# A change to a kernel

A Trainium2 kernel in raw Bass. Each change is traced through the code before it is run; then its result is given, and at the end why.

## The inputs

From the reference program:

~~~python
D_MODEL = 1024
BATCH = 1
SEQ = 512
DEPTH = 1
CHUNK = 64
N_MEM = 256
EPS = 1e-6
A_HEADS = 16
A_KV_HEADS = 2
A_HEAD_DIM = 64
A_GROUP = A_HEADS // A_KV_HEADS
WINDOW = 128
WIN_CHUNKS = WINDOW // CHUNK
KEY_SPAN = WIN_CHUNKS * CHUNK
REL_BUCKETS = 32
REL_MAX_DIST = WINDOW
X_HEADS = 4
X_HEAD_DIM = 128
POOL_WINDOWS = (2, 4, 8, 16)
POOL_GROUPS = len(POOL_WINDOWS)
POOL_GROUP_DIM = 128
POOL_WIDTH = POOL_GROUPS * POOL_GROUP_DIM
N_BRANCH = 3
D_FF = -(-8 * D_MODEL // 768) * 256
A_Q = A_HEADS * A_HEAD_DIM
A_KV = A_KV_HEADS * A_HEAD_DIM
X_Q = X_HEADS * X_HEAD_DIM
IN_COLS = A_Q + 2 * A_KV + X_Q + POOL_WIDTH + N_BRANCH * D_MODEL
kernel_name = "hybrid_swa_sink_pool_memxattn_block"
_drawn_inputs = setup_inputs
def setup_inputs(seed: int = 0) -> dict:
    key = jax.random.key(seed)
    ks = jax.random.split(key, 24)
    f32 = jnp.float32
    def nrm(k, shape, fan_in):
        return jax.random.normal(k, shape, f32) * (fan_in ** -0.5)
    def gain(k, shape):
        return jnp.ones(shape, f32) + 0.02 * jax.random.normal(k, shape, f32)
    L = DEPTH
    return {
        "x": jax.random.normal(ks[0], (BATCH, SEQ, D_MODEL), f32),
        "mem": jax.random.normal(ks[1], (BATCH, N_MEM, D_MODEL), f32),
        "norm_mix_pre": gain(ks[2], (L, D_MODEL)),
        "norm_mix_post": gain(ks[3], (L, D_MODEL)),
        "norm_mem": gain(ks[4], (L, D_MODEL)),
        "w_in": nrm(ks[5], (L, D_MODEL, IN_COLS), D_MODEL),
        "rel_bias": 0.1 * jax.random.normal(ks[6], (REL_BUCKETS, A_HEADS), f32),
        "attn_sinks": 0.5 * jax.random.normal(ks[7], (L, A_HEADS), f32),
        "w_mem_kv": nrm(ks[8], (L, D_MODEL, 2 * X_Q), D_MODEL),
        "w_pool_map": nrm(ks[9], (L, POOL_GROUPS, POOL_GROUP_DIM, POOL_GROUP_DIM), POOL_GROUP_DIM),
        "pool_scale": gain(ks[10], (L, POOL_WIDTH)),
        "w_branch_a": nrm(ks[11], (L, A_Q, D_MODEL), A_Q),
        "w_branch_x": nrm(ks[12], (L, X_Q, D_MODEL), X_Q),
        "w_branch_p": nrm(ks[13], (L, POOL_WIDTH, D_MODEL), POOL_WIDTH),
        "w_out": nrm(ks[14], (L, D_MODEL, D_MODEL), D_MODEL),
        "norm_ffn_pre": gain(ks[15], (L, D_MODEL)),
        "norm_ffn_post": gain(ks[16], (L, D_MODEL)),
        "w_ffn_gate": nrm(ks[17], (L, D_MODEL, D_FF), D_MODEL),
        "w_ffn_up": nrm(ks[18], (L, D_MODEL, D_FF), D_MODEL),
        "w_ffn_down": nrm(ks[19], (L, D_FF, D_MODEL), D_FF),
    }
def setup_inputs(seed=0):
    import zlib
    import numpy as np
    out = dict(_drawn_inputs(seed))
    spreads = {}
    factors = {'norm_mix_pre': 3.073,
     'norm_mix_post': 3.653,
     'norm_mem': 8.0,
     'rel_bias': 14.997,
     'attn_sinks': 64.0,
     'pool_scale': 9.841,
     'norm_ffn_pre': 3.447,
     'norm_ffn_post': 51.976}
    for name, (base, spread) in spreads.items():
        noise = np.random.default_rng([zlib.crc32(name.encode()), seed]).standard_normal(out[name].shape)
        drawn = base * np.exp(spread * noise) if base else spread * noise
        out[name] = __import__('jax').numpy.asarray(drawn.astype(out[name].dtype))
    for name, factor in factors.items():
        out[name] = (out[name] * factor).astype(out[name].dtype)
    return out
~~~

## The kernel

This version passes the check below. Parts that the changes do not touch are left out, as marked.

~~~python
import math
from contextlib import ExitStack
import numpy as np
import concourse.bass as bass
from concourse import mybir
F32 = mybir.dt.float32
F32R = mybir.dt.float32r
BF16 = mybir.dt.bfloat16
ALU = mybir.AluOpType
ACT = mybir.ActivationFunctionType
AX_X = mybir.AxisListType.X
P = 128
SEQ, D, N_MEM = 512, 1024, 256
TT, MT, KT = SEQ // P, N_MEM // P, D // P
CHUNK = 64
NC_ = SEQ // CHUNK
A_HEADS, HD, GROUPS = 16, 64, 2
KEYS = 2 * CHUNK
X_HEADS = 4
POOL_WINDOWS = (2, 4, 8, 16)
PAD = 16
# ... lines 22 to 30 left out
PIN_COL = QX_COL + X_HEADS * P
GATE_COL = PIN_COL + 4 * P
A_UNITS = GROUPS * NC_ // 2
X_UNITS = X_HEADS
# ... lines 35 to 52 left out
    large = exact + (np.log(np.maximum(n, 1) / exact) / np.log(KEYS / exact) * (nb - exact)).astype(np.int32)
    ids = (rel > 0) * nb + np.where(n < exact, n, np.minimum(large, nb - 1))
    cuts = [0] + [i for i in range(1, len(ids)) if ids[i] != ids[i - 1]] + [len(ids)]
    return [(a, b, int(ids[a])) for a, b in zip(cuts, cuts[1:])]
def products():
# ... lines 58 to 64 stand in the diff
    steps += [[("pin", g)] for g in range(4)]
    def gates(jp):
        return [[("gate", 6 * jp + 2 * b + i)] for b in range(3) for i in range(2)]
    def merge(jp):
        a = [[("a", 2 * jp)], [("a", 2 * jp + 1)]]
        return a + [[("p", j), ("x", j)] for j in (2 * jp, 2 * jp + 1)]
    steps += gates(0) + gates(1)
    steps += merge(0) + gates(2) + merge(1) + gates(3) + merge(2) + merge(3)
    steps[MEM_SUM].append(("mem_sum", 0))
    steps[MEM_SUM + 2].append(("mem_scale", 0))
    first = steps.index([("pin", 0)])
    for g in range(4):
        steps[first + 3 + 2 * g].append(("map", g))
    n = len(steps)
    stream = [("step", s) for s in range(n)]
    for c, at in ((1, n - 2), (0, n - 6)):
        stream[at:at] = [("out", 2 * c), ("out", 2 * c + 1)]
    stream += [("out", k) for k in range(4, KT)]
    stream += [("ffn", e) for e in range(4)]
    stream += [("down", k) for k in range(FT)]
    return steps, stream
def encoder_block(nc, x, x_t, mem_t, g_mix_pre, g_mix_post, g_mem, w_in, rel_bias, sinks, w_mem_kv, w_pool_map,
                  pool_scale, w_branch_a, w_branch_x, w_branch_p, w_out, g_ffn_pre, g_ffn_post,
                  w_gate, w_up, w_down, out):
    steps, stream = plan()
    NS = len(steps)
    tiles = [t for s in steps for t in s]
    tile_no = {t: n for n, t in enumerate(tiles)}
    step_end = np.cumsum([len(s) for s in steps]).tolist()
    at_stream = {g: n for n, g in enumerate(stream)}
    UNIT0 = steps.index([("q", 5)])
    copied_kinds = ("mem", "k", "v", "q", "qx", "pin", "gate")
    copied_no, merged_no = {}, {}
    for t in tiles:
        d = copied_no if t[0] in copied_kinds else merged_no
# ... lines 100 to 102 left out
    def row_bcast(v, n=D):
        return ap(v, 0, [[0, P], [1, n]])
    BASE = 16512
    def sb(name, kb, shape, dt=F32):
        return nc.alloc_sbuf_tensor_at(name, shape, dt, offset=BASE + int(kb * KB))
    raw = [sb(f"raw{i}", 8 * i, [P, 2, 1024]) for i in range(2)]
    narrow_at = [16, 24, 32, 196]
    w_hi = [sb(f"w_hi{i}", a, [P, 8, P], F32R) for i, a in enumerate(narrow_at)]
    w_lo = [sb(f"w_lo{i}", a + 4, [P, 8, P], F32R) for i, a in enumerate(narrow_at)]
    hT_hi, hT_lo = sb("hT_hi", 40, [P, KT, SEQ], F32R), sb("hT_lo", 56, [P, KT, SEQ], F32R)
    memT_hi, memT_lo = sb("memT_hi", 72, [P, KT, N_MEM], F32R), sb("memT_lo", 80, [P, KT, N_MEM], F32R)
    gates = sb("gates", 72, [P, 12, SEQ])
    k_dup = sb("k_dup", 96, [P, GROUPS, CHUNK + SEQ])
    v_c = sb("v_c", 100.5, [P, NC_, P])
    raw_early = sb("raw_early", 104.5, [P, 2, 1024])
    bias = sb("bias", 104.5, [P, GROUPS, 4, KEYS])
    mv = sb("mv", 108.5, [P, MT, X_HEADS, P])
# ... lines 120 to 122 left out
    mrg_hi, mrg_lo = sb("mrg_hi", 96, [P, KT, SEQ], F32R), sb("mrg_lo", 112, [P, KT, SEQ], F32R)
    oa_hi, oa_lo = sb("oa_hi", 128, [P, 8, SEQ], F32R), sb("oa_lo", 144, [P, 8, SEQ], F32R)
    xT_in = sb("xT_in", 128, [P, KT, SEQ])
    x_in = sb("x_in", 128, [P, TT, D])
    memT_in = sb("memT_in", 144, [P, KT, N_MEM])
    square0 = sb("square0", 152, [P, D])
    mem_sq = sb("mem_sq", 160, [P, KT, N_MEM])
    diag = sb("diag", 168, [P, MT, P])
    x_diag = sb("x_diag", 170, [P, TT, P])
    x_rows = [sb("x_row", 116.5, [P, SEQ]), sb("x_row_late", 202, [P, SEQ])]
# ... lines 133 to 139 stand in the diff
    qx = sb("qx", 192, [P, X_HEADS, SEQ])
    mk = sb("mk", 200, [P, X_HEADS, N_MEM])
    mixed = [sb(f"mixed{i}", 192 + 2 * i, [P, SEQ]) for i in range(2)]
    part = sb("part", 200, [P, SEQ])
    out_at = [40, 48, 56, 64, 72, 80, 88, 196]
    wo_hi = [sb(f"wo_hi{k}", a, [P, D], F32R) for k, a in enumerate(out_at)]
    wo_lo = [sb(f"wo_lo{k}", a + 4, [P, D], F32R) for k, a in enumerate(out_at)]
    x1 = sb("x1", 128, [P, TT, D])
    g_post_b = sb("g_post_b", 144, [P, D])
    h2 = {}
    for i, b in enumerate(("B11", "B21", "B12", "B22")):
        h2[b] = [sb(f"{b}_{part}", 148 + 8 * i + 4 * m, [P, 4, 2 * P], F32R) for m, part in enumerate(("hi", "lo"))]
    for i, b in enumerate(("T1", "T2", "T3", "T4")):
        h2[b] = [sb(f"{b}_{part}", 40 + 8 * i + 4 * m, [P, 4, 2 * P], F32R) for m, part in enumerate(("hi", "lo"))]
    y = [sb(f"y{i}", 180 + 4 * i, [P, D]) for i in range(2)]
    g_ffn_pre_b = sb("g_ffn_pre_b", 188, [P, D])
    f = sb("f", 84, [P, FT, SEQ])
    plain = {b: sb(f"{b}_f32", 112 + 4 * i, [P, 4, 2 * P]) for i, b in enumerate(("B11", "B21", "B12", "B22"))}
    plain |= {b: sb(f"{b}_f32", 96 + 4 * i, [P, 4, 2 * P]) for i, b in enumerate(("T1", "T2", "T3", "T4"))}
    sums = [sb("sum_odd", 180, [P, 4, 2 * P]), sb("sum_even", 184, [P, 4, 2 * P])]
    op_at = [72, 76, 80, 16, 20, 24, 28]
    op_slot = [[sb(f"op{i}_{part}", a, [P, 4, 2 * P], F32R) for a, part in zip(at, ("hi", "lo"))]
               for i, at in enumerate(((72, 76), (80, 192), (16, 20), (24, 28)))]
    up_out, gate_out = sb("up_out", 32, [P, 2, SEQ]), sb("gate_out", 36, [P, 2, SEQ])
    kept = {u: sb(u, 196 + 2 * n, [P, 2, 2 * P]) for n, u in enumerate(("U1", "U2", "U3"))}
    y_post = [sb(f"y_post{i}", 32 + 4 * i, [P, D]) for i in range(2)]
    down_at = [180, 188, 148, 156, 48, 40, 56, 64, 172]
    ND = len(down_at)
    wd_hi = [sb(f"wd_hi{k}", a, [P, D], F32R) for k, a in enumerate(down_at)]
# ... lines 169 to 175 left out
    ident = sb("ident", 206, [P, P])
# ... lines 177 to 190 left out
    rstd = small("rstd", [P, 20])
# ... lines 192 to 199 left out
    NORM_X, NORM_MIX, NORM_POST, NORM_MEM = 0, TT, 3 * TT, 4 * TT
    norm_parts = [1] * NORM_MIX + [2, 1] * TT + [2] * TT
    norm_part = [sum(norm_parts[:n]) for n in range(len(norm_parts))]
    with ExitStack() as ctx:
        pair = [ctx.enter_context(nc.psum_tensor(f"pair{i}", [P, 2, SEQ], F32)) for i in range(4)]
        def bk(i):
            return pair[i // 2][:, i % 2, :]
        def row_bank(t, h):
            return bk(2 * PAIR_OF[t] + h)
# ... lines 209 to 211 left out
        for n, t in enumerate(tiles):
            step = next(i for i, end in enumerate(step_end) if n < end)
            free = 3 if UNIT0 - 2 <= step <= UNIT0 + 2 * UNITS + 1 else 4
            last = {b: m for m, b in enumerate(bank_of)}
            b = min(range(free), key=lambda i: last.get(i, -1))
            bank_of.append(b)
            bank_before[n] = last.get(b)
        last_in_o_bank = max(n for n, b in enumerate(bank_of) if b == O_BANK and n < step_end[UNIT0])
        first_in_o_bank = min(n for n, b in enumerate(bank_of) if b == O_BANK and n >= step_end[UNIT0])
# ... lines 221 to 227 stand in the diff
        x_diag_ready, x_scaled, x_row_ready = (sem(n) for n in ("x_diag_ready", "x_scaled", "x_row_ready"))
        x_again = [sem(f"x_again{i}") for i in range(TT)]
        gain_loaded = {n: sem(f"gain_{n}") for n in ("mem", "pre", "post", "ffn_pre", "ffn_post")}
        rel_loaded, rel_built, rel_saved, bias_loaded = (sem(n) for n in ("rel_loaded", "rel_built", "rel_saved", "bias_loaded"))
        smalls_loaded = sem("smalls_loaded")
        consts_ready, pads_ready, warmed = sem("consts_ready"), sem("pads_ready"), sem("warmed")
        ones_ready = sem("ones_ready")
        pool_chain, vec_chain = sem("pool_chain"), sem("vec_chain")
        weights_hi, weights_split = sem("weights_hi"), sem("weights_split")
        half_in, half_hi, half_split = sem("half_in"), sem("half_hi"), sem("half_split")
        mem_hi_done, mem_split = sem("mem_hi_done"), sem("mem_split")
        mem_squared, mem_summed, mem_rstd_ready, diag_ready = (sem(n) for n in ("mem_squared", "mem_summed", "mem_rstd_ready", "diag_ready"))
        squares_summed, rstd_ready = sem("squares_summed"), sem("rstd_ready")
        rows_normed, rows_turned, turned_hi, turned_split = (sem(n) for n in ("rows_normed", "rows_turned", "turned_hi", "turned_split"))
# ... lines 242 to 247 stand in the diff
        out_full, rows_gained, x1_ready = sem("out_full"), sem("rows_gained"), sem("x1_ready")
        ffn_full, silu_ready, f_ready, f_hi_done, f_split = (sem(n) for n in ("ffn_full", "silu_ready", "f_ready", "f_hi_done", "f_split"))
        plain_ready, t_hi_done, t_split = sem("plain_ready"), sem("t_hi_done"), sem("t_split")
        block_in = {b: sem(f"{b}_in") for b in ("A11", "A12", "A21", "A22")}
        sums_ready = sem("sums_ready")
        ops_hi, ops_split, product_done = sem("ops_hi"), sem("ops_split"), sem("product_done")
        kept_ready, blocks_out, silu_done = sem("kept_ready"), sem("blocks_out"), sem("silu_done")
        down_used, down_full, result_ready, stored = (sem(n) for n in ("down_used", "down_full", "result_ready", "stored"))
# ... lines 256 to 260 left out
        def chunk_halves(first):
# ... lines 262 to 267 left out
            else:
                t, i = steps[n][0]
                if t == "p":
                    return [v[:, :, P * i:P * i + 2 * P] for v in (wp_v, wx_v)]
                if t == "mem":
# ... lines 273 to 275 left out
                elif t == "gate":
                    v, col = w_in_v, GATE_COL + D * (i % 6 // 2) + 2 * P * (i // 6)
# ... lines 278 to 282 left out
        def raw_view(s):
            r = raw_of(s // 2)
            if stream[s][0] in ("out", "down"):
                return r[:, s % 2, :]
            return r[:, :, :].rearrange("p a (k c) -> p (a k) c", c=2 * P)[:, :, P * (s % 2):P * (s % 2) + P]
        def split_at(s):
            kind, n = stream[s]
            if kind == "step":
                return w_hi[n % 3][:, :, :], w_lo[n % 3][:, :, :]
            if kind == "ffn":
                return w_hi[n % 4][:, :, :], w_lo[n % 4][:, :, :]
            if kind == "out":
                return wo_hi[n][:, :], wo_lo[n][:, :]
            return wd_hi[n % ND][:, :], wd_lo[n % ND][:, :]
# ... lines 297 to 303 stand in the diff
                eng.wait_ge(tile_full, len(tiles))
                eng.wait_ge(mrg_split, KT)
            elif kind == "ffn" and n < 3:
                eng.wait_ge(tile_full, len(tiles))
            elif kind == "ffn" and n == 3:
                eng.wait_ge(out_full, TT)
            elif kind == "down" and n < 2:
                if n == 0:
                    eng.wait_ge(ops_split, OPS * PAIRS)
                else:
                    eng.wait_ge(product_done, OPS * (PAIRS - 1) + 6)
            elif kind == "down" and n < ND:
                eng.wait_ge(product_done, OPS * (PAIRS - 1) + n - 1)
# ... lines 317 to 323 stand in the diff
            elif s % 2 == 0:
                eng.wait_ge(raw_in[s // 2 % 2], raw_count(s // 2))
            wait_split_free(eng, s)
            eng.activation(split_at(s)[0], raw_view(s), ACT.Copy).then_inc(weights_hi, 1)
        def split_lo(eng, s):
            eng.wait_ge(weights_hi, s + 1)
            hi, lo = split_at(s)
            eng.tensor_tensor(lo, raw_view(s), hi.bitcast(F32), ALU.subtract).then_inc(weights_split, 1)
        def stream_upto(step):
            return at_stream[("step", min(step + 2, NS - 1))] + 1
# ... lines 334 to 337 left out
        def unit_at(step, phase):
            u, r = divmod(step - UNIT0, 2)
            return u if r == phase and 0 <= u < UNITS else None
        def o_at(u, hi):
            kind, a, b = unit_of(u)
            if kind == "a":
                at = 2 * CHUNK * b
                v = (oa_hi if hi else oa_lo)[:, 4 * a:4 * a + 4, at:at + 2 * CHUNK]
                return v.rearrange("p j (c t) -> p c j t", c=2)
            return (ox_hi if hi else ox_lo)[:, a, :]
        def o_psum(u):
            v = bk(O_BANK)
            return v.rearrange("p (c j t) -> p c j t", c=2, j=4) if u < A_UNITS else v
        def turned_at(e, hi):
            return (hT_hi if hi else hT_lo)[:, e, :]
        def as4(v):
            return v.rearrange("p (j q) -> p j q", j=4)
# ... lines 355 to 361 stand in the diff
            return raw[i][:, :, :].rearrange("p a (k c) -> p (a k) c", c=2 * P)
        def block_of(name):
            if name[0] == "S":
                return sums[(int(name[1]) + 1) % 2][:, :, :]
# ... lines 366 to 375 left out
        def h2_at(t, h, hi):
            return h2[f"B{h + 1}{t // 2 + 1}"][0 if hi else 1][:, :, P * (t % 2):P * (t % 2) + P]
        block = ctx.enter_context(nc.Block())
        @block.sync
        def _(sp):
            chunks = len(stream) // 2
            def load_half(c, h, signal):
                src, dst = chunk_halves(stream[2 * c])[h], raw_of(c)[:, h, :]
                if len(src.shape) == 3:
                    dst = dst.rearrange("p (k n) -> p k n", k=4)
                sp.dma_start(dst, src).then_inc(signal, 16)
            def load_chunk(c):
# ... lines 388 to 394 stand in the diff
            for h, signal in enumerate((half_in, raw_in[0])):
                sp.dma_start(memT_in[:, 4 * h:4 * h + 4, :], mem_t[:, 4 * h:4 * h + 4, :]).then_inc(mem_loaded[h], 16)
                load_half(0, h, signal)
            load_chunk(1)
# ... lines 399 to 409 left out
            sp.wait_ge(turned_split, KT)
# ... lines 411 to 416 left out
            for i in range(4 * GROUPS):
# ... lines 418 to 421 left out
                g, pr = divmod(i, 4)
# ... lines 423 to 429 left out
            sp.wait_ge(tile_full, len(tiles))
# ... lines 431 to 441 left out
            sp.wait_ge(weights_split, FFN0 + 2)
            load_block("A11", 1)
            load_block("A12", 1)
            sp.wait_ge(weights_split, FFN0 + 4)
# ... lines 446 to 458 left out
            for c in range(first_down, chunks):
# ... lines 460 to 463 left out
                else:
                    sp.wait_ge(weights_split, 2 * c - 2)
# ... lines 466 to 473 left out
        def _(pool):
            pool.memset(ident[:, :], 0.0).then_inc(pool_chain, 1)
            pool.memset(ones[:, :], 1.0).then_inc(ones_ready, 1)
            pool.memset(inv_d[:, :], 1.0 / D).then_inc(ones_ready, 1)
# ... lines 478 to 503 left out
            for m in range(MT):
                c = NORM_MEM + m
                pool.tensor_tensor(rstd[:, c:c + 1], meansq[:, c:c + 1], minus_half[:, :], ALU.pow).then_inc(mem_rstd_ready, 1)
            pool.wait_ge(rows_turned, E_V - KT)
# ... lines 508 to 510 left out
            for g, w in enumerate(POOL_WINDOWS):
                src = pooled[g % 2]
                pool.wait_ge(tile_copied, copied_no[("pin", g)])
                if g >= 1:
                    pool.wait_ge(tile_full, tile_no[("map", g - 1)] + 1)
# ... lines 516 to 523 left out
                pool.tensor_tensor(diff[:, PAD:], diff[:, PAD:], src[:, PAD:], ALU.subtract).then_inc(pool_diff_ready, 1)
# ... lines 525 to 527 left out
            pool.wait_ge(rows_turned, E_V - KT + 2 * TT)
            for t in (1, 2):
                pool.wait_ge(turned_split, E_V + 2 * t + 2)
# ... lines 531 to 539 left out
        def _(act):
# ... lines 541 to 549 left out
            def x_hi(e):
                act.activation(turned_at(e, True), xT_in[:, e, :], ACT.Copy, scale=g_pre_c[:, e:e + 1]).then_inc(turned_hi, 1)
            def probsT_copy(u):
                act.wait_ge(probs_turned, u + 1)
                act.activation(probs[:, :, :], turned[:, :, :].rearrange("p a (b k) -> p (a b) k", b=4), ACT.Copy)\
                   .then_inc(probsT_ready, 1)
            def exps(u):
# ... lines 557 to 563 left out
                else:
                    flat = probs[:, :, :].rearrange("p (t m) k -> p t (m k)", t=4)
                    for i in range(4):
                        at = N_MEM * (i % 2)
                        ins = act.activation(flat[:, i, :], scores[:, i // 2, at:at + N_MEM], ACT.Exp,
                                             bias=neg_max[:, i:i + 1], scale=HD_SCALE, accum_out=row_sum[:, i:i + 1])
                    ins.then_inc(exps_done, 1)
            def o_hi(u):
                act.wait_ge(o_full, u + 1)
                act.activation(o_at(u, True), o_psum(u), ACT.Copy).then_inc(o_hi_done, 1)
            def take(t):
                kind, i = t
                n = tile_no[t]
# ... lines 577 to 583 stand in the diff
            def sigmoids(j):
                for b in range(3):
                    i = 6 * (j // 2) + 2 * b + j % 2
                    act.wait_ge(tile_copied, copied_no[("gate", i)])
                    v = gates[:, i % 12, :]
                    act.activation(v, v, ACT.Sigmoid).then_inc(sigmoid_ready, 1)
            def merged_hi(j):
                act.wait_ge(mixed_ready, j + 1)
                act.activation(mrg_hi[:, j, :], mixed[j % 2][:, :], ACT.Copy).then_inc(mrg_hi_done, 1)
            act.wait_ge(gain_loaded["mem"], 16)
            for h, (loaded, n, done_hi) in enumerate(((half_in, 16, half_hi), (raw_in[0], 16, weights_hi))):
                act.wait_ge(mem_loaded[h], 16)
                for k in range(4 * h, 4 * h + 4):
                    act.activation(memT_hi[:, k, :], memT_in[:, k, :], ACT.Copy, scale=g_mem_c[:, k:k + 1])\
                       .then_inc(mem_hi_done, 1)
                act.wait_ge(loaded, n)
# ... lines 600 to 606 stand in the diff
                if s >= 2 and steps[s - 2][0][0] == "p":
                    merged_hi(steps[s - 2][0][1])
                while done < stream_upto(s):
                    split_hi(act, done)
                    done += 1
                if unit_at(s, 1) is not None:
                    probsT_copy(unit_at(s, 1))
                if s >= 1:
                    for t in steps[s - 1]:
                        if t[0] in ("mem", "map"):
# ... lines 617 to 633 left out
                if steps[s][0][0] == "a":
                    sigmoids(steps[s][0][1])
            for j in (KT - 2, KT - 1):
                merged_hi(j)
            def h2_hi(t):
                for h in range(2):
                    act.wait_ge(rows_turned, E_V - KT + 2 * t + h + 1)
# ... lines 641 to 657 left out
            def operand_hi(j, m):
# ... lines 659 to 663 left out
                act.activation(op_slot[m % 4][0][:, :, :], op_source(m), ACT.Copy).then_inc(ops_hi, 1)
            def t_hi(b, n):
                act.wait_ge(plain_ready, n)
                act.activation(h2[b][0][:, :, :], plain[b][:, :, :], ACT.Copy).then_inc(t_hi_done, 1)
            def plain_copy(t):
                act.wait_ge(out_full, TT)
                for h in range(2):
                    act.wait_ge(turned_split, E_V + 2 * t + h + 1)
                    act.activation(plain[f"B{h + 1}{t // 2 + 1}"][:, :, P * (t % 2):P * (t % 2) + P], as4(row_bank(t, h)),
                                   ACT.Copy).then_inc(plain_ready, 1)
            def keep(u):
                act.activation(kept[u][:, :, :], both("A"), ACT.Copy).then_inc(kept_ready, 1)
# ... lines 676 to 678 left out
            def down_f_hi(k):
# ... lines 680 to 684 left out
                act.activation(df_hi[k % NF][:, :], f[:, k, :], ACT.Copy).then_inc(f_hi_done, 1)
# ... lines 686 to 698 left out
            act.activation(gate_out[:, 0, :], bk(2), ACT.Silu).then_inc(silu_ready, 1)
            act.wait_ge(ffn_full, 4)
            act.activation(gate_out[:, 1, :], bk(3), ACT.Silu).then_inc(silu_ready, 1)
# ... lines 702 to 744 left out
        def _(dve):
# ... lines 746 to 750 left out
            def norm_rows(dst, src, n, gain):
                dve.wait_ge(rstd_ready, n + 1)
                dve.scalar_tensor_tensor(out=dst, in0=src, scalar=rstd[:, n:n + 1], in1=gain, op0=ALU.mult,
                                         op1=ALU.mult).then_inc(rows_normed, 1)
            def x_lo(e):
                dve.wait_ge(turned_hi, e + 1)
                dve.scalar_tensor_tensor(out=turned_at(e, False), in0=xT_in[:, e, :], scalar=g_pre_c[:, e:e + 1],
                                         in1=turned_at(e, True).bitcast(F32), op0=ALU.mult, op1=ALU.subtract)\
                   .then_inc(turned_split, 1)
            def scaled_take(t):
# ... lines 761 to 763 left out
                dve.wait_ge(tile_full, n + 1)
                if kind == "k":
                    dve.wait_ge(tile_copied, copied_no[("mem", 7)])
# ... lines 767 to 771 left out
                    ins.then_inc(tile_copied, 1)
                    return
                if kind == "v":
                    dst = vT[:, CHUNK:]
                elif kind == "q":
                    dst = q[:, i // 2, :, i % 2, :]
                    src, row = (v[:, :].rearrange("p (c t) -> p c t", c=NC_) for v in (src, row))
                elif kind == "qx":
                    dst = qx[:, i, :]
                elif kind == "pin":
                    if i >= 2:
                        dve.wait_ge(pool_diff_ready, i - 1)
                    dve.wait_ge(rows_turned, E_V - KT)
                    dst = pooled[i % 2][:, PAD:]
                else:
                    if i >= 12:
                        dve.wait_ge(mrg_split, 2 * (i // 6) - 2)
                    dst = gates[:, i % 12, :]
                if kind != "q":
                    src, row = src[:, :], row[:, :]
                dve.tensor_tensor(dst, src, row, ALU.mult).then_inc(tile_copied, 1)
# ... lines 793 to 796 left out
            def maxima(u):
                kind, a, b = unit_of(u)
                dve.wait_ge(scores_full, u + 1)
                if kind == "a":
# ... lines 801 to 806 left out
                    for c in range(2):
                        dve.scalar_tensor_tensor(out=probs[:, 4 * c:4 * c + 4, :].rearrange("p (a b) k -> p a (b k)", a=2),
                                                 in0=scores[:, :, 2 * KEYS * c:2 * KEYS * c + 2 * KEYS], scalar=A_SCALE,
                                                 in1=bias[:, a, :, :].rearrange("p (a b) k -> p a (b k)", a=2),
                                                 op0=ALU.mult, op1=ALU.add).then_inc(scores_read, 1)
# ... lines 812 to 818 left out
                    dve.tensor_scalar(neg_max[:, :], row_max[:, :], -1.0, None, ALU.mult).then_inc(neg_max_ready, 1)
# ... lines 820 to 845 left out
            def merge(t):
# ... lines 847 to 850 left out
                dve.wait_ge(tile_full, n + 1)
# ... lines 852 to 854 left out
                dst = mixed[j % 2] if kind == "a" else part
                dve.tensor_tensor(dst[:, :], bk(bank_of[n]), gate, ALU.mult).then_inc(tile_merged, 1)
# ... lines 857 to 868 left out
            def mem_evicted(t):
# ... lines 870 to 872 left out
                dve.wait_ge(tile_full, n + 1)
                if kind == "mem_sum":
                    c = NORM_MEM
                    dve.tensor_scalar(meansq[:, c:c + MT], src[:, 0:MT], 1.0, EPS, ALU.mult, ALU.add).then_inc(tile_merged, 1)
                else:
                    dve.wait_ge(tile_copied, copied_no[("mem", X_HEADS - 1)])
                    scale = ap(src, 0, [list(src.ap[0]), [0, X_HEADS], [1, N_MEM]])
                    dve.tensor_tensor(mk[:, :, :], mk[:, :, :], scale, ALU.mult).then_inc(tile_merged, 1)
# ... lines 881 to 889 left out
            def mem_diagonal():
                for m in range(MT):
                    dve.wait_ge(mem_rstd_ready, m + 1)
                    dve.tensor_scalar(diag[:, m, :], ident[:, :], rstd[:, NORM_MEM + m:NORM_MEM + m + 1], None, ALU.mult)\
                       .then_inc(diag_ready, 1)
            dve.wait_ge(gain_loaded["mem"], 16)
            for h, (hi_done, signal) in enumerate(((half_hi, half_split), (weights_hi, weights_split))):
                for k in range(4 * h, 4 * h + 4):
                    dve.wait_ge(mem_hi_done, k + 1)
                    dve.scalar_tensor_tensor(out=memT_lo[:, k, :], in0=memT_in[:, k, :], scalar=g_mem_c[:, k:k + 1],
                                             in1=memT_hi[:, k, :].bitcast(F32), op0=ALU.mult, op1=ALU.subtract)\
                       .then_inc(mem_split, 1)
                ks = slice(4 * h, 4 * h + 4)
                for i in range(2):
                    dve.wait_ge(hi_done, i + 1)
# ... lines 905 to 911 stand in the diff
                if s >= 2 and steps[s - 2][0][0] == "p":
                    merged_lo(steps[s - 2][0][1])
                if unit_at(s, 0) is not None:
                    maxima(unit_at(s, 0))
                if unit_at(s, 1) is not None:
                    normalise(unit_at(s, 1))
                while done < stream_upto(s):
                    split_lo(dve, done)
                    done += 1
# ... lines 921 to 925 left out
                if s == X_SCALE:
                    for t in range(TT):
                        dve.wait_ge(rstd_ready, NORM_X + t + 1)
                        dve.tensor_scalar(x_diag[:, t, :], ident[:, :], rstd[:, NORM_X + t:NORM_X + t + 1], None, ALU.mult)\
                           .then_inc(x_diag_ready, 1)
                if s == X_SCALE + 1:
                    dve.wait_ge(x_scaled, 1)
                    dve.tensor_copy(x_rows[0][:, :], bk(SCALE_BANK)).then_inc(x_row_ready, 1)
# ... lines 934 to 939 left out
                if s >= 1:
                    for t in steps[s - 1]:
                        if t in copied_no and t[0] not in ("mem", "k"):
# ... lines 943 to 953 left out
                if s == 1:
                    dve.wait_ge(rel_loaded, 16)
                    ranges = bucket_ranges()
                    for n, (a, b, bucket) in enumerate(ranges):
                        ins = dve.tensor_copy(rel_row[:, a:b], relT[:, bucket:bucket + 1].to_broadcast([A_HEADS, b - a]))
                        if n == len(ranges) - 1:
                            ins = dve.memset(rel_row[:, b:192], 0.0)
                    ins.then_inc(rel_built, 1)
# ... lines 962 to 974 stand in the diff
                merged_lo(j)
            def gained(t, h, n, number, y=y):
                dve.wait_ge(squares_summed, norm_part[n] + h + 1)
                dve.tensor_tensor(y[t % 2][:, 512 * h:512 * h + 512], row_bank(t, h),
                                  g_post_b[:, 512 * h:512 * h + 512], ALU.mult).then_inc(rows_gained, 1)
                dve.wait_ge(rows_gained, number)
            def add_rows(t, n, lo, hi, y=y):
                return dve.scalar_tensor_tensor(out=x1[:, t, lo:hi], in0=y[t % 2][:, lo:hi], scalar=rstd[:, n:n + 1],
                                                in1=x1[:, t, lo:hi], op0=ALU.mult, op1=ALU.add)
            def h2_lo(t):
                for h in range(2):
                    dve.wait_ge(turned_hi, E_X + 2 * t + h + 1)
                    dve.tensor_tensor(h2_at(t, h, False), as4(row_bank(t, h)), h2_at(t, h, True).bitcast(F32),
                                      ALU.subtract).then_inc(turned_split, 1)
            while done < at_stream[("ffn", 0)]:
                split_lo(dve, done)
                done += 1
            dve.wait_ge(gain_loaded["post"], 16)
            dve.wait_ge(gain_loaded["ffn_pre"], 16)
            for t in range(TT):
# ... lines 995 to 997 left out
                if t >= 2:
                    dve.wait_ge(rows_turned, E_V - KT + 2 * t - 2)
# ... lines 1000 to 1002 left out
                add_rows(t, NORM_MIX + 2 * t, 0, D).then_inc(x1_ready, 1)
# ... lines 1004 to 1007 left out
            def operand_lo(j, m):
                hi, lo = op_slot[m % 4]
                dve.wait_ge(ops_hi, op_number(j, m))
                dve.tensor_tensor(lo[:, :, :], op_source(m), hi[:, :, :].bitcast(F32), ALU.subtract).then_inc(ops_split, 1)
# ... lines 1012 to 1028 left out
            def t_lo(b, number):
                hi, lo = h2[b]
                dve.wait_ge(t_hi_done, number)
                dve.tensor_tensor(lo[:, :, :], plain[b][:, :, :], hi[:, :, :].bitcast(F32), ALU.subtract).then_inc(t_split, 1)
            def first_f(i):
                dve.wait_ge(silu_ready, i + 1)
                dve.tensor_tensor(f[:, i, :], gate_out[:, i, :], bk(i), ALU.mult).then_inc(f_ready, 1)
# ... lines 1036 to 1038 left out
            def f_out(j):
                dve.wait_ge(silu_done, j)
                dve.tensor_tensor(f_pair(j), up_out[:, :, :], gate_out[:, :, :], ALU.mult).then_inc(f_ready, 2)
# ... lines 1042 to 1118 left out
        def _(pe):
            def three(dst, whi, wlo, xhi, xlo, first, last, swap=False, onto=False):
                pairs = [(whi, xhi), (whi, xlo), (wlo, xhi)]
                if swap:
                    pairs = [(xhi, whi), (xhi, wlo), (xlo, whi)]
                for n, (a, b) in enumerate(pairs):
                    ins = pe.matmul(dst, a, b, start=first and n == 0, stop=last and n == 2,
                                    skip_group_check=onto)
                return ins
            def turn_to(dst, src):
                for i in range(4):
                    ins = pe.transpose(dst[:, P * i:P * i + P], src[:, P * i:P * i + P], ident[:, :])
                ins.then_inc(rows_turned, 1)
            def tile(t, s, midway=None):
                kind, i = t
                n = tile_no[t]
                dst = bk(bank_of[n])
                if n == first_in_o_bank:
                    pe.wait_ge(o_split, UNITS)
                elif bank_before[n] is not None:
                    before = tiles[bank_before[n]]
                    if before in copied_no:
                        pe.wait_ge(tile_copied, copied_no[before])
                    else:
                        pe.wait_ge(tile_merged, merged_no[before])
                if kind == "map":
                    pe.wait_ge(pool_diff_ready, i + 1)
                    pe.matmul(dst, w_map[:, i, :], diff_at(i)[:, PAD:], start=True, stop=True).then_inc(tile_full, 1)
                    return
                if kind == "mem_sum":
                    pe.wait_ge(mem_summed, 1)
                    for m in range(MT):
                        ins = pe.matmul(dst[:, m:m + 1], mem_sq[:, 0, P * m:P * m + P], inv_d[:, :], start=True, stop=True)
                    ins.then_inc(tile_full, 1)
                    return
                if kind == "mem_scale":
                    pe.wait_ge(diag_ready, MT)
                    for m in range(MT):
                        ins = pe.matmul(dst[:, P * m:P * m + P], ones[:, :], diag[:, m, :], start=True, stop=True)
# ... lines 1158 to 1164 stand in the diff
                    xhi, xlo = {"a": (oa_hi, oa_lo), "p": (op_hi, op_lo), "x": (ox_hi, ox_lo)}[kind]
                else:
                    xhi, xlo = hT_hi, hT_lo
                if kind == "a":
                    pe.wait_ge(o_split, A_UNITS)
                if kind == "p":
                    pe.wait_ge(tile_merged, merged_no[("map", 3)])
                if kind == "x":
# ... lines 1173 to 1178 stand in the diff
                    ins = three(dst, whi[:, k, :], wlo[:, k, :], xhi[:, kx, :], xlo[:, kx, :],
                                k == ks[0], k == ks[-1])
                    if midway and k == ks[5 * len(ks) // 8 - 1]:
                        midway()
                ins.then_inc(tile_full, 1)
            def first_tiles():
                for h, signal in enumerate((half_split, weights_split)):
                    for i in range(2):
                        pe.wait_ge(signal, i + 1)
                        for k in range(4 * h, 4 * h + 4):
                            if i == 0:
                                pe.wait_ge(mem_split, k + 1)
                            ins = three(bk(i)[:, 0:N_MEM], w_hi[i][:, k, :], w_lo[i][:, k, :], memT_hi[:, k, :],
                                        memT_lo[:, k, :], k == 0, k == KT - 1)
                        if h == 1:
                            ins.then_inc(tile_full, 1)
            def unit_scores(u):
# ... lines 1196 to 1198 left out
                else:
                    pe.wait_ge(turned_split, E_V)
                if u > A_UNITS:
                    pe.wait_ge(exps_done, u)
                if kind == "a":
                    pe.wait_ge(tile_copied, copied_no[("q", 4 * a + 3)])
                    for n in range(8):
                        c, j, half = n // 4, n // 2 % 2, n % 2
                        pr, lo = 2 * half + j, 64 * half
                        at, ch = KEYS * (2 * c + pr % 2), 2 * b + c
                        ins = pe.matmul(scores[:, pr // 2, at:at + KEYS],
                                        q[lo:lo + 64, 2 * a + pr % 2, ch, :, :].rearrange("p j t -> p (j t)"),
                                        k_dup[lo:lo + 64, a, CHUNK * ch:CHUNK * ch + KEYS], start=True, stop=True)
                else:
                    pe.wait_ge(tile_copied, copied_no[("qx", a)])
                    pe.wait_ge(tile_merged, merged_no[("mem_scale", 0)])
                    for i in range(4):
                        at = N_MEM * (i % 2)
                        ins = pe.matmul(scores[:, i // 2, at:at + N_MEM], qx[:, a, P * i:P * i + P], mk[:, a, :],
                                        start=True, stop=True)
                ins.then_inc(scores_full, 1)
            def unit_turn(u):
# ... lines 1221 to 1223 left out
                for i in range(8):
                    at = i if u < A_UNITS else 4 * (i % 2) + i // 2
                    ins = pe.transpose(turned[:, at // 4, P * (at % 4):P * (at % 4) + P], probs[:, i, :], ident[:, :])
                ins.then_inc(probs_turned, 1)
            def unit_out(u):
# ... lines 1229 to 1232 left out
                else:
                    pe.wait_ge(tile_copied, copied_no[tiles[last_in_o_bank]])
                if kind == "a":
                    for c in range(2):
                        for half in range(2):
                            i = 4 * c + 2 * half
                            ins = pe.matmul(bk(O_BANK)[64 * half:64 * half + 64, 2 * P * c:2 * P * c + 2 * P],
# ... lines 1240 to 1245 stand in the diff
                ins.then_inc(o_full, 1)
            def warm_up(n, bank):
                for _ in range(n):
                    pe.transpose(bk(bank)[:, 0:P], ident[:, :], ident[:, :])
# ... lines 1250 to 1253 left out
            for s in range(2, NS):
# ... lines 1255 to 1259 left out
                for t in steps[s]:
                    tile(t, s, midway)
                    midway = None
                if s == X_SCALE:
                    for t in range(TT):
                        pe.wait_ge(x_diag_ready, t + 1)
                        ins = pe.matmul(bk(SCALE_BANK)[:, P * t:P * t + P], ones[:, :], x_diag[:, t, :], start=True, stop=True)
                    ins.then_inc(x_scaled, 1)
# ... lines 1268 to 1278 stand in the diff
                            c = 4 * half + i
                            ins = pe.transpose(bk(4 + e % 4)[:, P * i:P * i + P], vT[:, CHUNK * c:CHUNK * c + P], ident[:, :])
                        ins.then_inc(rows_turned, 1)
            def turn_h2(t):
# ... lines 1283 to 1285 left out
            for t in range(TT):
                if t == 1:
                    pe.wait_ge(tile_merged, merged_no[tiles[-1]])
                for k in range(KT):
                    if t == 0:
                        pe.wait_ge(weights_split, at_stream[("out", k)] + 1)
                        pe.wait_ge(mrg_split, k + 1)
                    for h in range(2):
                        ins = three(row_bank(t, h), wo_hi[k][:, 512 * h:512 * h + 512], wo_lo[k][:, 512 * h:512 * h + 512],
                                    mrg_hi[:, k, P * t:P * t + P], mrg_lo[:, k, P * t:P * t + P],
                                    k == 0, k == KT - 1, swap=True)
# ... lines 1297 to 1299 left out
            def ffn_part(e, half):
                for k in range(KT):
                    xhi, xlo = h2[f"B{k // 4 + 1}{half + 1}"]
                    ins = three(bk(e)[:, 2 * P * half:2 * P * half + 2 * P], w_hi[e][:, k, :], w_lo[e][:, k, :],
                                xhi[:, k % 4, :], xlo[:, k % 4, :], k == 0, k == KT - 1)
                return ins
            for i in range(4):
                if i == 3:
                    turn_h2(TT - 1)
                pe.wait_ge(weights_split, FFN0 + i + 1)
                pe.wait_ge(turned_split, E_V + (4 if i < 2 else 6))
                ffn_part(i, 0)
            pe.wait_ge(turned_split, E_V + 8)
# ... lines 1313 to 1355 left out
            for k in range(FT - TAIL):
                pe.wait_ge(weights_split, at_stream[("down", k)] + 1)
# ... lines 1358 to 1365 left out
            for t in range(TT):
                for h in range(2):
                    for k in range(FT - TAIL, FT):
                        if t == 0 and h == 0:
                            pe.wait_ge(weights_split, at_stream[("down", k)] + 1)
# ... lines 1371 to 1405 left out
~~~

## The check

Each version is built for the chip and then run in the instruction-level simulator with its race detector on. The run must end, and the outputs must be finite and agree with the reference within bounds. A version can fail by a data race, a semaphore race, a deadlock, NaN or inf, wrong values, a read of memory that it has not written, or a refusal by the build. The simulator fills memory that was never written with NaN and refuses most reads of bytes that still belong to an earlier tile.

## Change 1, to the kernel above

~~~diff
--- before.py
+++ after.py
@@ -58,7 +58,7 @@
     return [("P1", "A11", "B11", "A"), ("P2", "A12", "B21", "B"), ("P6", "S2", "T2", "A"), ("P5", "S1", "T1", "C"),
             ("P7", "S3", "T3", "A"), ("P4", "A22", "T4", "D"), ("P3", "S4", "B22", "C")]
 def plan():
-    steps = [[("mem", h)] for h in (4, 5, 6, 7, 0, 1, 2, 3)]
+    steps = [[("mem", h)] for h in range(8)]
     steps += [[("k", 0)], [("v", 0)]]
     steps += [[("q", j)] for j in range(8)]
     steps += [[("qx", h)] for h in range(X_HEADS)]
@@ -133,7 +133,8 @@
     q = sb("q", 160, [P, 4, NC_, 2, CHUNK])
     ox_hi, ox_lo = sb("ox_hi", 160, [P, 4, SEQ], F32R), sb("ox_lo", 168, [P, 4, SEQ], F32R)
     op_hi, op_lo = sb("op_hi", 176, [P, 4, SEQ], F32R), sb("op_lo", 184, [P, 4, SEQ], F32R)
-    mvT = sb("mvT", 176, [P, X_HEADS, N_MEM])
+    mv_raw = sb("mv_raw", 176, [P, MT, X_HEADS, P])
+    w_pair = [sb(f"w_pair{i}", a, [P, 2, 2 * D], F32R) for i, a in enumerate(narrow_at[:2])]
     rel_row = sb("rel_row", 180, [A_HEADS, 192])
     bias_back = sb("bias_back", 184, [P, GROUPS, 4, KEYS])
     relT = sb("relT", 181, [A_HEADS, REL_BUCKETS])
@@ -221,7 +222,7 @@
         def sem(name):
             return ctx.enter_context(nc.semaphore(name))
         raw_in = [sem(f"raw_in{i}") for i in range(2)]
-        early_in = sem("early_in")
+        early_in, second_in = sem("early_in"), sem("second_in")
         mem_loaded = [sem(f"mem_loaded{i}") for i in range(2)]
         x_loaded = [sem(f"x_loaded{i}") for i in range(TT)]
         xT_loaded = [sem(f"xT_loaded{i}") for i in range(4)]
@@ -242,6 +243,7 @@
         tile_full, tile_copied, tile_merged = sem("tile_full"), sem("tile_copied"), sem("tile_merged")
         scores_full, scores_read, neg_max_ready, exps_done = (sem(n) for n in ("scores_full", "scores_read", "neg_max_ready", "exps_done"))
         probs_ready, probs_turned, probsT_ready = (sem(n) for n in ("probs_ready", "probs_turned", "probsT_ready"))
+        mv_ready = sem("mv_ready")
         o_full, o_hi_done, o_split = sem("o_full"), sem("o_hi_done"), sem("o_split")
         pool_diff_ready, map_hi_done = sem("pool_diff_ready"), sem("map_hi_done")
         sigmoid_ready, mixed_ready, mrg_hi_done, mrg_split = (sem(n) for n in ("sigmoid_ready", "mixed_ready", "mrg_hi_done", "mrg_split"))
@@ -297,7 +299,7 @@
         def wait_split_free(eng, s):
             kind, n = stream[s]
             if kind == "step" and n >= 3:
-                eng.wait_ge(tile_full, step_end[n - 3])
+                eng.wait_ge(tile_full, step_end[n - 3 + (n - 3 in MV_FIRST)])
             elif kind == "out" and n < 4:
                 eng.wait_ge(tile_full, tile_no[("gate", 23)] + 1)
             elif kind == "out":
@@ -317,7 +319,7 @@
             elif kind == "down":
                 eng.wait_ge(down_used, n - ND + 1)
         def raw_count(c):
-            return 32 * (c // 2 + 1) - (0 if c % 2 else 16 if c == 0 else 48)
+            return 32 * (c // 2 + 1) - (16 if c < 2 or c % 2 else 48)
         def split_hi(eng, s):
             if s == 4:
                 eng.wait_ge(early_in, 32)
@@ -355,7 +357,8 @@
         tile_step = {t: i for i, group in enumerate(steps) for t in group}
         ROW_MOVES, SCALE_BANK = 40, 6
         E_X = KT
-        E_MV, E_V = E_X + 2, E_X + 4
+        E_MV, E_V = E_X, E_X + 2
+        MV_FIRST = (4, 6)
         FFN0 = at_stream[("ffn", 0)]
         UP, GATE = FFN0 // 2 % 2, 1 - FFN0 // 2 % 2
         def whole_chunk(i):
@@ -388,7 +391,7 @@
                 if c >= 3:
                     sp.wait_ge(weights_split, 2 if c == 4 else 2 * c - 2)
                 for h in range(2):
-                    load_half(c, h, early_in if c == 2 else raw_in[c % 2])
+                    load_half(c, h, early_in if c == 2 else second_in if c == 1 and h == 0 else raw_in[c % 2])
             def load_x(i):
                 sp.dma_start(xT_in[:, 2 * i:2 * i + 2, :], x_t[:, 2 * i:2 * i + 2, :]).then_inc(xT_loaded[i], 16)
             sp.dma_start(g_mem_c[:, :], g_mem).then_inc(gain_loaded["mem"], 16)
@@ -577,7 +580,8 @@
                 src = bk(bank_of[n])
                 act.wait_ge(tile_full, n + 1)
                 if kind == "mem":
-                    dst = mk[:, i, :] if i < X_HEADS else mvT[:, i - X_HEADS, :]
+                    c, m = divmod(i - X_HEADS, 2)
+                    dst = mk[:, i, :] if i < X_HEADS else mv_raw[:, m, 2 * c:2 * c + 2, :].rearrange("p h d -> p (h d)")
                     act.activation(dst, src[:, 0:N_MEM], ACT.Copy).then_inc(tile_copied, 1)
                 elif kind == "map":
                     act.activation(op_hi[:, i, :], src, ACT.Copy, scale=scale_p[:, i:i + 1]).then_inc(map_hi_done, 1)
@@ -600,7 +604,11 @@
                 ks = slice(4 * h, 4 * h + 4)
                 for i in range(2):
                     act.activation(split_at(i)[0][:, ks, :], raw_view(i)[:, ks, :], ACT.Copy).then_inc(done_hi, 1)
-            done = 2
+            act.wait_ge(second_in, 16)
+            act.activation(split_at(2)[0][:, 0:4, :], raw_view(2)[:, 0:4, :], ACT.Copy).then_inc(half_hi, 1)
+            act.wait_ge(raw_in[1], 16)
+            act.activation(split_at(2)[0][:, 4:8, :], raw_view(2)[:, 4:8, :], ACT.Copy).then_inc(weights_hi, 1)
+            done = 3
             for s in range(NS):
                 if unit_at(s - 2, 0) is not None:
                     o_hi(unit_at(s - 2, 0))
@@ -905,7 +913,12 @@
                     hi, lo = split_at(i)
                     dve.tensor_tensor(lo[:, ks, :], raw_view(i)[:, ks, :], hi[:, ks, :].bitcast(F32), ALU.subtract)\
                        .then_inc(signal, 1)
-            done = 2
+            hi, lo = split_at(2)
+            for ks, hi_done, n, signal in ((slice(0, 4), half_hi, 3, half_split), (slice(4, 8), weights_hi, 3, weights_split)):
+                dve.wait_ge(hi_done, n)
+                dve.tensor_tensor(lo[:, ks, :], raw_view(2)[:, ks, :], hi[:, ks, :].bitcast(F32), ALU.subtract)\
+                   .then_inc(signal, 1)
+            done = 3
             for s in range(NS):
                 if unit_at(s - 2, 0) is not None:
                     o_lo(unit_at(s - 2, 0))
@@ -962,13 +975,13 @@
                 if s == 11:
                     for e in range(E_X, E_V):
                         dve.wait_ge(rows_turned, e + 1 - KT)
-                        if e < E_MV:
-                            c = NORM_MEM + e - E_X
-                            ins = dve.tensor_scalar(mv[:, e - E_X, :, :], as4(bk(4 + e % 4)), rstd[:, c:c + 1], None,
-                                                    ALU.mult)
-                        else:
-                            ins = dve.tensor_copy(v_c[:, 4 * (e - E_MV):4 * (e - E_MV) + 4, :], as4(bk(4 + e % 4)))
-                        ins.then_inc(turned_split, 1)
+                        dve.tensor_copy(v_c[:, 4 * (e - E_MV):4 * (e - E_MV) + 4, :], as4(bk(4 + e % 4)))\
+                           .then_inc(turned_split, 1)
+                    dve.wait_ge(tile_copied, copied_no[("mem", 7)])
+                    for m in range(MT):
+                        c = NORM_MEM + m
+                        dve.tensor_scalar(mv[:, m, :, :], mv_raw[:, m, :, :], rstd[:, c:c + 1], None, ALU.mult)\
+                           .then_inc(mv_ready, 1)
             for t in steps[NS - 1]:
                 merge(t)
             for j in (KT - 2, KT - 1):
@@ -1158,7 +1171,20 @@
                     ins.then_inc(tile_full, 1)
                     return
                 whi, wlo = w_hi[s % 3], w_lo[s % 3]
-                pe.wait_ge(weights_split, at_stream[("step", s)] + 1)
+                if s == 2:
+                    pe.wait_ge(half_split, 3)
+                else:
+                    pe.wait_ge(weights_split, at_stream[("step", s)] + 1)
+                if kind == "mem" and i >= X_HEADS:
+                    m = i % 2
+                    pe.wait_ge(weights_split, at_stream[("step", s - m)] + 2)
+                    w = w_pair[(s - m) % 3]
+                    for k in range(KT):
+                        ins = three(dst[:, 0:2 * P], w[:, :, P * k:P * k + P], w[:, :, D + P * k:D + P * k + P],
+                                    memT_hi[:, k, P * m:P * m + P], memT_lo[:, k, P * m:P * m + P],
+                                    k == 0, k == KT - 1, swap=True)
+                    ins.then_inc(tile_full, 1)
+                    return
                 if kind == "mem":
                     xhi, xlo, dst = memT_hi, memT_lo, dst[:, 0:N_MEM]
                 elif kind in ("a", "p", "x"):
@@ -1173,6 +1199,8 @@
                     pe.wait_ge(o_split, UNITS)
                 ks = {"p": range(4), "x": range(4, 8)}.get(kind, range(8))
                 for k in ks:
+                    if s == 2 and k == 4:
+                        pe.wait_ge(weights_split, 3)
                     kx = k - 4 if kind == "x" else k
                     if kind == "k":
                         pe.wait_ge(turned_split, k + 1)
@@ -1240,6 +1268,7 @@
                                             v_c[:, 2 * b + c, 64 * a:64 * a + 64], probs[:, i:i + 2, :],
                                             start=True, stop=True)
                 else:
+                    pe.wait_ge(mv_ready, MT)
                     for m in range(MT):
                         ins = pe.matmul(bk(O_BANK), mv[:, m, a, :], probs[:, 4 * m:4 * m + 4, :],
                                         start=(m == 0), stop=(m == MT - 1))
@@ -1268,11 +1297,6 @@
                 if s == 10:
                     pe.wait_ge(tile_copied, copied_no[("v", 0)])
                     pe.wait_ge(x_row_ready, 1)
-                    for m in range(MT):
-                        e = E_X + m
-                        for h in range(X_HEADS):
-                            ins = pe.transpose(bk(4 + e % 4)[:, P * h:P * h + P], mvT[:, h, P * m:P * m + P], ident[:, :])
-                        ins.then_inc(rows_turned, 1)
                     for half in range(2):
                         e = E_MV + half
                         for i in range(4):
~~~

### Trace

1. Diff in order.
 - `plan`: memory steps become ("mem",0)…("mem",7), one per step 0–7.
 - `mvT` (176, 4 KiB) becomes `mv_raw`, same place and size; `w_pair` aliases 16–32 and 24–40 KiB.
 - New semaphores `second_in`, `mv_ready`.
 - `wait_split_free` waits one step longer when n-3 is 4 or 6; `raw_count` changes.
 - `E_MV, E_V` drop by two; `MV_FIRST = (4, 6)`.
 - Chunk 1 half 0 signals `second_in`.
 - ACT `take` writes `mv_raw`; ACT and DVE split step 2 by halves before their loops.
 - DVE at s == 11 drops the two mv evictions and scales `mv_raw` into `mv`.
 - PE: split waits for step 2, a swapped product for mem 4–7, a `mv_ready` wait, and the mv transposes removed.

2. Are the aliases on the right slots? `narrow_at[:2]` is 16, 24. `[P, 2, 2*D]` in four bytes is 16 KiB, each of the two rows 8 KiB: 1024 hi elements, then 1024 lo. `w_pair[1]` covers `w_hi[1]` 24, `w_lo[1]` 28, `w_hi[2]` 32, `w_lo[2]` 36. At s = 4 and 5, (s-m)%3 = 1, and steps 4 and 5 live in slots 1 and 2. At s = 6 and 7 the index is 0, covering slots 0 and 1, where 6 and 7 live. Index 2 would not exist, but it never arises. `w[:, :, P*k:P*k+P]` is hi of both heads and the `D +` slice is lo. The bytes are written under the `w_hi`/`w_lo` names in F32R, ordered by `weights_split`.

3. Is the swapped product right? The stationary operand is `memT_hi[:, k, P*m:P*m+P]` (128 tokens), the moving one [P,2,128], the output [128 tokens, 256]. That is 256 columns in one bank, within the PSUM page's limit, with fp32 accumulation. The start flag is set on k = 0 only, and m = 0 and m = 1 are separate tiles. `divmod(i - X_HEADS, 2)` gives i=4 (0,0), 5 (0,1), 6 (1,0), 7 (1,1); the destination is heads 2c, 2c+1 for token block m. Tokens lie on partitions, so `rstd[:, c:c+1]` scales per token, and `mv[:, m, a, :]` has the layout the removed transposes gave. The result agrees.

4. Can a weight slot be overwritten while the second half of a pair still reads it? Split 7 writes slot 1 and waits `step_end[5]`, past both readers 4 and 5. Split 8 (slot 2) waits `step_end[5]`. Split 9 (slot 0) waits `step_end[7]`, and split 10 (slot 1) also `step_end[7]`. Split 6 writes slot 0, last read by step 3, and waits `step_end[3]`. DVE's lo writes follow through `weights_hi`. Every reader is covered.

5. Do those longer waits close a cycle? PE step 4 waits `weights_split` 6, i.e. split 5, which waits only `step_end[2]`. PE step 6 waits 8, i.e. split 7, which ACT issues in its trip s = 5 after `step_end[5]`. Step 5's tile needs splits 4 and 5 and a bank whose former tile is about four tiles old, taken by ACT at s = 2 or 3. In trip 7, split 9 waits `step_end[7]`; step 7 needs split 7, already issued, and an older bank.

6. One remaining doubt there: `mem_sum` and `mem_scale` sit in steps `MEM_SUM` and `MEM_SUM + 2`, whose value is left out, as is the place of the `mem_diagonal()` call. Were `mem_scale` in step 7 and its diagonal made on DVE after split 9, trip 7 would stall: DVE's split 9 waits ACT's, which waits `step_end[7]`. Nothing printed shows that arrangement, and an earlier diagonal leaves no cycle. It stays a risk, not a finding.

7. Chunk 1 counts. `load_half(1, 0)` adds 16 to `second_in`, half 1 adds 16 to `raw_in[1]`. ACT waits 16 on each. `raw_count(3)` = 64-16 = 48 = 16+32; `raw_count(5)` = 80 = 48+32. For raw 0: c = 0 gives 16, c = 4 gives 96-48 = 48 = 16+32, chunk 2 being on `early_in`. Can chunk 3 fill the count of 16 early? `load_chunk(3)` waits `weights_split` 4, after steps 2 and 3 are split. The DMA page's warning about two in-flight transfers on one semaphore therefore does not bite: only one transfer is outstanding on `raw_in[1]` at that wait.

8. Step 2 by halves. Half h of a raw chunk holds k 4h…4h+3, matching `[:, 0:4, :]` and `[:, 4:8, :]`. ACT raises `half_hi` to 3 and `weights_hi` to 3; DVE waits 3 on each and raises `half_split` and `weights_split` to 3. PE waits `half_split` 3 and, at k == 4, `weights_split` 3. Each semaphore has one incrementing engine, ACT and DVE being strict FIFO, so 1, 2, 3 arrive in order. With `done = 3`, trip 0 has `stream_upto(0)` = 3 and splits nothing; trip 1 makes split 3 after `step_end[0]`. Slot 2 is fresh at step 2, so no free wait is missing.

9. `tile_copied` order. mem 0–7 now number 1–8. `mem_evicted` waits mem 3 = 4, enough for all of `mk`, since only ACT increments up to 8. DVE's "k" waits mem 7 = 8 before its own increment, so ACT's and DVE's counts cannot swap. The order holds.

10. Removed transposes. `rows_turned` loses 2 and `turned_split` loses 2, and E_V = KT+2 matches. The v transposes move to banks 4+8%4 = 4 and 5, banks the removed mv transposes wrote at this same point. DVE's copies raise `turned_split` to 10 and the unit's first scores wait `turned_split` E_V in a printed branch. Bank 6 is still guarded by `x_row_ready`. Later waits are written relative to E_V; those left out are unseen.

11. `mv_raw` and `mv`. ACT writes `mv_raw` by s = 8; DVE waits `tile_copied` 8 before reading at s = 11. `op_hi` overlays 176, but its first write follows map 0, hence Pool's diff, hence DVE's pin copy, which follows s = 11 on the strict FIFO DVE; `mv_ready` is incremented on the scaling itself. `x_diag` ends at 172 and `rel_row` starts at 180. `mv` at 108.5 lies in `raw_early`, whose last reader, DVE's split 5, is far earlier. PE reads `mv` only after `mv_ready` 2. `mk` is written earlier than before, at 200–204; the printed sharers (`part`, `x_row_late`, `U3`, late weights) appear to be later-phase buffers.

12. Weighing: no printed line gives a fault. The riskiest new access is PE's read of the neighbouring weight slot through `w_pair`, closed by `step_end[n - 3 + (n - 3 in MV_FIRST)]` and the `+ 2` wait. The remaining exposure is the unseen `MEM_SUM` placement, which would show as a deadlock. The forecast is a pass.

Verdict before the run: it passes the check (chance of passing: 77 in 100).

### Result

The version read memory that it had not written, or went out of bounds.

~~~text
RuntimeError: Attempt to read data for sbuf tensor w_pair1_95 (id: 52) accessed memory that's potentially conflicting with
  - w_hi1_52 (line 107, 
~~~

## Trying a fix

The message, cut after `w_hi1_52 (line 107,`, says that a read of `w_pair1` touches bytes held by another tensor, `w_hi1`. Change 1 allocates `w_pair` over `narrow_at[:2]` and PE reads it at steps 4 to 7. Nothing ever writes under that name: ACT and DVE write `split_at(s)`, which is `w_hi[n % 3]` and `w_lo[n % 3]`. Index 1 comes first: at s = 4, m = 0, (4 - 0) % 3 is 1, so `w_pair1` spans 24 to 40 KiB, while its bytes belong to the slots' own tensors. Step 1 of the trace passed this aliasing as ordered by `weights_split`, but order does not pass ownership on. `w_pair0` at steps 6 and 7 has the same slip. A repair needs one tensor for writes and reads. The two pairs share slot 1, so it must hold all three slots. Splitting the matmul by head would give up the wide operand. `mv_raw` is written and read under its own name.

~~~diff
--- before.py
+++ after.py
@@ -108,6 +108,9 @@
     raw = [sb(f"raw{i}", 8 * i, [P, 2, 1024]) for i in range(2)]
     narrow_at = [16, 24, 32, 196]
-    w_hi = [sb(f"w_hi{i}", a, [P, 8, P], F32R) for i, a in enumerate(narrow_at)]
-    w_lo = [sb(f"w_lo{i}", a + 4, [P, 8, P], F32R) for i, a in enumerate(narrow_at)]
+    w_wide = sb("w_wide", narrow_at[0], [P, 3, 2 * D], F32R)
+    w_hi = [w_wide[:, i, 0:D].rearrange("p (k c) -> p k c", c=P) for i in range(3)]
+    w_lo = [w_wide[:, i, D:2 * D].rearrange("p (k c) -> p k c", c=P) for i in range(3)]
+    w_hi.append(sb("w_hi3", narrow_at[3], [P, 8, P], F32R))
+    w_lo.append(sb("w_lo3", narrow_at[3] + 4, [P, 8, P], F32R))
     hT_hi, hT_lo = sb("hT_hi", 40, [P, KT, SEQ], F32R), sb("hT_lo", 56, [P, KT, SEQ], F32R)
     memT_hi, memT_lo = sb("memT_hi", 72, [P, KT, N_MEM], F32R), sb("memT_lo", 80, [P, KT, N_MEM], F32R)
@@ -135,5 +138,5 @@
     op_hi, op_lo = sb("op_hi", 176, [P, 4, SEQ], F32R), sb("op_lo", 184, [P, 4, SEQ], F32R)
     mv_raw = sb("mv_raw", 176, [P, MT, X_HEADS, P])
-    w_pair = [sb(f"w_pair{i}", a, [P, 2, 2 * D], F32R) for i, a in enumerate(narrow_at[:2])]
+    w_pair = [w_wide[:, i:i + 2, :] for i in range(2)]
     rel_row = sb("rel_row", 180, [A_HEADS, 192])
     bias_back = sb("bias_back", 184, [P, GROUPS, 4, KEYS])
~~~

`w_wide` takes 3 * 2048 * 4 bytes, 24 KiB from 16 to 40, the addresses of the three old slots, so splits and paired reads now share one tensor. No wait or value changes. Later `op_slot`, `up_out` and `gate_out` overlay parts of it, which is harmless if ownership goes by bytes, as `f` over `plain` suggests. Uses of `w_hi[0]` to `w_hi[2]` now meet views. The unseen `MEM_SUM` placement could still hide a deadlock. A pass is likelier than not. Chance of passing: 80 in 100.

The patched version passed the check.

The run confirms that reads through slices of `w_wide` are accepted and that no deadlock was hidden; it was not run on a chip. Addresses, waits and instructions stay the same, so the patch quiets the check by meeting its ownership rule and gives up nothing of the change. Two matmuls by head over `w_hi` and `w_lo` should also meet the rule (not run). The try's "Step 1 of the trace passed this aliasing" is false: step 2 did.

## Why change 1 failed

The deciding rule comes from the stated check: most reads of bytes that still belong to an earlier tile are refused, however well semaphores order them. Before the change, PE read each weight slot through `w_hi[s % 3]` and `w_lo[s % 3]`, the names that `split_at` gives to the writers, so each read went to the owner of its bytes.

On a chip, only the checker objects: the addresses and dtype are the same, and PE's wait for `at_stream[("step", s - m)] + 2` covers both slots' splits. No chip run shows this (not run).

The trace in hindsight. Step 2 went wrong. It recorded "The bytes are written under the `w_hi`/`w_lo` names in F32R, ordered by `weights_split`" and closed there. It assumed that equal addresses and a semaphore make a read through another name legal. The check's own sentence about bytes that belong to an earlier tile, set beside `split_at`, gave the refusal before any run.

Step 12 ranked the read through `w_pair` as the riskiest new access, yet closed it with ordering alone, so "no printed line gives a fault" is false. In step 11 `mv_raw` also overlays other buffers, but ACT writes it under that name before DVE reads it; `w_pair` has no such write.

The deadlock risk of step 6 was left open. The patch touches neither the step order nor the waits behind it, and the patched version's run ended.

To carry over. When a change adds a second allocation over live buffers so as to read them in another shape, find a write of the same bytes under the new name, after the last write under the old name and before the first read. If there is none, this checker refuses most such reads however well semaphores order them; slices of one tensor avoid that.
